# A change to a kernel

A Trainium2 kernel in Tile. Each change is traced through the code before it is run; then its result is given, and at the end why.

## The inputs

From the reference program:

~~~python
D_MODEL = 1024
BATCH = 1
SEQ = 128
DEPTH = 1
DEC_BATCH = 1
DEC_SEQ = 1024
PAST_LEN = 128
GRID_W = 64
POOL_GROUPS = 4
POOL_GROUP_WIDTH = 128
POOL_WIDTH = POOL_GROUPS * POOL_GROUP_WIDTH
POOL_WINDOWS = (2, 4, 8, 16)
LRU_WIDTH = D_MODEL
LRU_HEADS = 16
LRU_HEAD_DIM = LRU_WIDTH // LRU_HEADS
CONV_WIDTH = 4
CONV_LEFT = 2
LRU_C = 8.0
N_EXPERTS = 16
EXPERT_FF = 2048
CAPACITY_FACTOR = 2
N_MOD = 6
IN_WIDTH = POOL_WIDTH + LRU_WIDTH + 2 * D_MODEL
EPS = 1e-6
kernel_name = 'hybrid_pool_rglru_ecmoe_diffusion_step'
_drawn_inputs = setup_inputs
def setup_inputs(seed: int = 0) -> dict:
    key = jax.random.key(seed)
    ks = jax.random.split(key, 32)
    f32 = jnp.float32
    D, P, R, H, Dh, E, F = D_MODEL, POOL_WIDTH, LRU_WIDTH, LRU_HEADS, LRU_HEAD_DIM, N_EXPERTS, EXPERT_FF
    def nrm(k, shape, s):
        return jax.random.normal(k, shape, f32) * s
    a0 = jax.random.uniform(ks[19], (DEPTH, 2, R), f32, 0.9, 0.999)
    return {
        'x_prompt': nrm(ks[0], (BATCH, SEQ, D), 1.0),
        'x_sample': nrm(ks[1], (DEC_BATCH, DEC_SEQ, D), 1.0),
        'state_lru': nrm(ks[2], (DEC_BATCH, DEPTH, 2, R), 0.5),
        'c': nrm(ks[3], (DEC_BATCH, D), 1.0),
        'c_ctx': nrm(ks[4], (D,), 1.0),
        'norm1_g': 1.0 + nrm(ks[5], (DEPTH, D), 0.02),
        'norm2_g': 1.0 + nrm(ks[6], (DEPTH, D), 0.02),
        'final_g': 1.0 + nrm(ks[7], (D,), 0.02),
        'w_mod': nrm(ks[8], (DEPTH, D, N_MOD * D), 0.5 * D ** -0.5),
        'b_mod': nrm(ks[9], (DEPTH, N_MOD * D), 0.02),
        'w_in': nrm(ks[10], (DEPTH, D, IN_WIDTH), D ** -0.5),
        'pool_w': nrm(ks[11], (DEPTH, POOL_GROUPS, POOL_GROUP_WIDTH, POOL_GROUP_WIDTH), POOL_GROUP_WIDTH ** -0.5),
        'pool_scale': 1.0 + nrm(ks[12], (DEPTH, P), 0.02),
        'conv_w': nrm(ks[13], (DEPTH, CONV_WIDTH, R), CONV_WIDTH ** -0.5),
        'conv_b': nrm(ks[14], (DEPTH, R), 0.02),
        'lru_wr': nrm(ks[15], (DEPTH, 2, H, Dh, Dh), Dh ** -0.5),
        'lru_br': nrm(ks[16], (DEPTH, 2, R), 0.02),
        'lru_wi': nrm(ks[17], (DEPTH, 2, H, Dh, Dh), Dh ** -0.5),
        'lru_bi': nrm(ks[18], (DEPTH, 2, R), 0.02),
        'lru_lambda': jnp.log(a0) - jnp.log1p(-a0),
        'w_br_pool': nrm(ks[20], (DEPTH, P, D), P ** -0.5),
        'w_br_lru': nrm(ks[21], (DEPTH, R, D), R ** -0.5),
        'w_out': nrm(ks[22], (DEPTH, D, D), D ** -0.5),
        'router_w': nrm(ks[23], (DEPTH, D, E), D ** -0.5),
        'exp_w1': nrm(ks[24], (DEPTH, E, D, F), D ** -0.5),
        'exp_w3': nrm(ks[25], (DEPTH, E, D, F), D ** -0.5),
        'exp_w2': nrm(ks[26], (DEPTH, E, F, D), F ** -0.5),
    }
def setup_inputs(seed=0):
    import zlib
    import numpy as np
    out = dict(_drawn_inputs(seed))
    spreads = {}
    factors = {'state_lru': 6.698,
     'norm1_g': 3.91,
     'norm2_g': 8.0,
     'final_g': 7.812,
     'pool_scale': 8.0,
     'lru_br': 8.0,
     'lru_bi': 7.358,
     'conv_b': 3.486}
    for name, (base, spread) in spreads.items():
        noise = np.random.default_rng([zlib.crc32(name.encode()), seed]).standard_normal(out[name].shape)
        drawn = base * np.exp(spread * noise) if base else spread * noise
        out[name] = jnp.asarray(drawn.astype(out[name].dtype))
    for name, factor in factors.items():
        out[name] = (out[name] * factor).astype(out[name].dtype)
    return out
~~~

## The kernel

This version passes the check below. Parts that the changes do not touch are left out, as marked.

~~~python
from contextlib import ExitStack
import concourse.bass as bass
import concourse.tile as tile
from concourse import mybir
from concourse._compat import with_exitstack
from concourse.masks import make_identity
F32 = mybir.dt.float32
F32R = mybir.dt.float32r
BF16 = mybir.dt.bfloat16
I32 = mybir.dt.int32
U32 = mybir.dt.uint32
AF = mybir.ActivationFunctionType
OP = mybir.AluOpType
# ... lines 14 to 16 left out
P = 128
D = 1024
KD = D // P
SP = 128
SL = 1024
T = SP + SL
NT = T // P
CH = 384
NCH = T // CH
PW = 512
KP = PW // P
E = 16
# ... lines 29 to 32 left out
S = CAP + PCAP
EPS = 1e-6
LW = 1161
LT = 1158
# ... lines 37 to 40 left out
def hybrid_step_kernel(ctx: ExitStack, tc: tile.TileContext, x_prompt, x_sample, state_lru, c, c_ctx,
# ... lines 42 to 45 left out
    V, A, G, PE, SY = nc.vector, nc.scalar, nc.gpsimd, nc.tensor, nc.sync
    def x_rows(i):
        return x_prompt[0] if i == 0 else x_sample[0, (i - 1) * P:i * P, :]
    const = ctx.enter_context(tc.tile_pool(name="const", bufs=1))
    dram = ctx.enter_context(tc.tile_pool(name="dram", bufs=1, space=DRAM))
    tpp = ctx.enter_context(tc.tile_pool(name="tpp", bufs=2, space=PSUM))
    ctx.enter_context(tc.manual_schedule())
    def tp_tile():
        return tpp.tile([P, 512], F32, name="tp")
    yh_d = dram.tile([KD, P, T], F32R, name="yh_d")
    yl_d = dram.tile([KD, P, T], F32R, name="yl_d")
    m_d = dram.tile([KD, P, T], F32, name="m_d")
    g2_d = dram.tile([KD, P, T], F32, name="g2_d")
    rows_d = dram.tile([8, D], F32, name="rows_d")
    hn_d = dram.tile([T, D], F32, name="hn_d")
    x3_d = dram.tile([SL, D], F32, name="x3_d")
    wstk = ExitStack()
    wp = wstk.enter_context(tc.tile_pool(name="wp", bufs=4, side="right"))
    p1 = ExitStack()
# ... lines 65 to 70 stand in the diff
        return bass.AP(tensor=ap.tensor, offset=ap.offset, ap=[[P, n], [1, P]])
    IA, ofs = {}, 0
    for nm, ap, n in (("c", c, 8), ("ctx", c_ctx, 8), ("n1", norm1_g, 8), ("n2", norm2_g, 8),
# ... lines 74 to 90 stand in the diff
        return col_a[:, IA[nm] + j:IA[nm] + j + 1]
    def cb(nm, j):
        return col_b[:, IB[nm] + j:IB[nm] + j + 1]
    lamc = col_a[:, IA["lam"]:IA["lam"] + 16]
    nk = const.tile([P, 16], F32, name="nk")
    pk = const.tile([P, 16], F32, name="pk")
    l_a = ini.tile([P, 16], F32, name="l_a")
    l_e = ini.tile([P, 16], F32, name="l_e")
    l_z = ini.tile([P, 16], F32, name="l_z")
    l_q = ini.tile([P, 16], F32, name="l_q")
    def softplus():
        A.activation(l_a, lamc, AF.Abs)
        A.activation(l_e, l_a, AF.Exp, scale=-1.0)
        V.tensor_scalar(l_z, l_e, 2.0, None, op0=OP.add)
        V.reciprocal(l_z, l_z)
        V.tensor_tensor(l_z, l_e, l_z, op=OP.mult)
        V.tensor_tensor(l_q, l_z, l_z, op=OP.mult)
        V.tensor_scalar(l_a, l_q, 1.0 / 17.0, 1.0 / 15.0, op0=OP.mult, op1=OP.add)
        for n in (13, 11, 9, 7, 5, 3, 1):
            V.tensor_tensor(l_a, l_a, l_q, op=OP.mult)
            V.tensor_scalar(l_a, l_a, 1.0 / n, None, op0=OP.add)
        V.tensor_tensor(l_a, l_a, l_z, op=OP.mult)
        V.tensor_scalar(l_e, lamc, -1.0, 0.0, op0=OP.mult, op1=OP.max)
        V.scalar_tensor_tensor(l_a, l_a, 2.0, l_e, op0=OP.mult, op1=OP.add)
        V.tensor_scalar(pk, l_a, 8.0, None, op0=OP.mult)
        V.tensor_scalar(nk, l_a, -8.0, None, op0=OP.mult)
    def rms(ss, tag, n):
# ... lines 118 to 120 left out
        def go(s, which=(0, 1)):
# ... lines 122 to 127 left out
            V.tensor_tensor(q[:, s], q[:, s], v[:, s], op=OP.mult)
            V.tensor_tensor(q[:, s], q[:, s], r[:, s], op=OP.add)
            V.tensor_scalar(q[:, s], q[:, s], 0.5, None, op0=OP.mult)
            V.reciprocal(r[:, s], q[:, s])
        return r, go
    modc = const.tile([P, 3, 2, 16], F32, name="modc")
    s1 = const.tile([P, 2, KD], F32, name="s1")
    modcol = const.tile([P, 8, KD], F32, name="modcol")
    st_c = const.tile([P, 2, KD], F32, name="st_c")
    ss1 = const.tile([P, NT], F32, name="ss1")
    ss2 = const.tile([P, NT], F32, name="ss2")
    ss3 = const.tile([P, NT], F32, name="ss3")
    rs1, go1 = rms(ss1, "a", NT)
    rs2, go2 = rms(ss2, "b", NT)
    rs3, go3 = rms(ss3, "c", NT)
    pa = ExitStack()
# ... lines 144 to 161 stand in the diff
        PE.matmul(out, whi, xlo, start=False, stop=False)
        PE.matmul(out, wlo, xhi, start=False, stop=last)
    hn_hi = big.tile([P, KD, T], F32R, name="hn_hi", tag="H1")
    hn_lo = big.tile([P, KD, T], F32R, name="hn_lo", tag="H2")
    wm = w_mod[0]
    pmod = ExitStack()
    mrp = pmod.enter_context(tc.tile_pool(name="mrp", bufs=1, side="right"))
    def mod_cols(g, a0, na, mrow):
        t = tp_tile()
        for a in range(na):
            PE.transpose(t[:, 4 * a:4 * a + 4], mrow[:, a * P:(a + 1) * P], ident[:4, :4])
        tv = t[:, :4 * na].rearrange("p (a r) -> p a r", r=4)
        bm = col_b[:, IB["bm"] + g * 16 + a0:IB["bm"] + g * 16 + a0 + na]
        mtmp = mrp.tile([P, na, 2], F32, name="mtmp", bufs=2)
        V.tensor_tensor(mtmp, tv[:, :, 0:2], bm[:, :, None].to_broadcast([P, na, 2]), op=OP.add)
        V.tensor_tensor(modc[:, g, :, a0:a0 + na].rearrange("p z a -> p a z"), tv[:, :, 2:4], mtmp, op=OP.add)
# ... lines 178 to 198 stand in the diff
            need.append((i, w[:, c0:c0 + P], KP if kind == "bp" else KD, P))
    raws, spl = {}, {}
    issued = [0]
# ... lines 202 to 209 stand in the diff
    def do_split(n):
# ... lines 211 to 219 stand in the diff
        for k in range(kt):
            mm3(a3[:, ch, :CH], hi[:, k, :], lo[:, k, :], xh[:, k, cs], xl[:, k, cs], k == 0, k == kt - 1)
            if hook is not None:
                hook(k)
    def dense(w, kt, xh, xl):
        a3 = acc_tile()
        for ch in range(NCH):
            dense_chunk(a3, w, kt, xh, xl, ch)
# ... lines 228 to 246 stand in the diff
    tpb = tp_tile()
    PE.transpose(tpb[:, :n_b], par_b[:n_b], ident[:n_b, :n_b])
    V.tensor_copy(col_b[:, :n_b], tpb[:, :n_b])
# ... lines 250 to 346 stand in the diff
    sgp = psg.enter_context(tc.tile_pool(name="sgp", bufs=2))
    lw = ExitStack()
    lp = lw.enter_context(tc.tile_pool(name="lp", bufs=1))
    vpad = lp.tile([P, LW], F32, name="vpad")
    for a, b in ((0, 2), (LL, LL + 2), (1156, LW)):
        G.memset(vpad[:, a:b], 0.0)
    graw = lp.tile([P, 4, P], F32, name="graw")
    G.memset(graw, 0.0)
    LR = {}
    def load_gates(j):
        for m, w in enumerate((lru_wr, lru_wi)):
            for h in range(2):
                SY.dma_start(graw[h * 64:(h + 1) * 64, 2 * m:2 * m + 2, h * 64:(h + 1) * 64],
                             w[0, :, 2 * j + h].rearrange("z d e -> d z e"))
    def v_evac(a3):
        A.copy(vpad[:, 2:2 + SP], a3[:, 0, :SP])
        A.copy(vpad[:, 132:132 + 256], a3[:, 0, SP:CH])
        A.copy(vpad[:, 388:388 + 768].rearrange("p (a b) -> p a b", a=2), a3[:, 1:3, :CH])
    def conv(j):
        vc = lp.tile([P, LT], F32, name="vc", bufs=2)
        V.tensor_scalar(vc, vpad[:, 2:2 + LT], ca("cw", 16 + j), ca("cb", j), op0=OP.mult, op1=OP.add)
        for k, o in ((0, 0), (1, 1), (3, 3)):
            V.scalar_tensor_tensor(vc, vpad[:, o:o + LT], ca("cw", 8 * k + j), vc, op0=OP.mult, op1=OP.add)
        vhi = lp.tile([P, LT], F32R, name="vhi")
        vlo = lp.tile([P, LT], F32R, name="vlo")
        V.tensor_copy(vhi, vc)
        G.tensor_tensor(vlo, vc, vhi.bitcast(F32), op=OP.subtract)
        ghi = lp.tile([P, 4, P], F32R, name="ghi")
        glo = lp.tile([P, 4, P], F32R, name="glo")
        V.tensor_copy(ghi, graw)
        V.tensor_tensor(glo, graw, ghi.bitcast(F32), op=OP.subtract)
        if j + 1 < KD:
            load_gates(j + 1)
        LR[j] = (vc, vhi, vlo, ghi, glo)
    def gates(j):
        vc, vhi, vlo, ghi, glo = LR[j]
        gt = []
        for m in range(4):
            a3 = acc_tile()
            for ch in range(3):
                cs = slice(ch * 386, (ch + 1) * 386)
                mm3(a3[:, ch, :386], ghi[:, m, :], glo[:, m, :], vhi[:, cs], vlo[:, cs], True, True)
            r = lp.tile([P, LT], F32, name="gate", bufs=5)
# ... lines 390 to 395 stand in the diff
            A.activation(t, gt[z], AF.Tanh, scale=pk[:, 8 * z + j:8 * z + j + 1])
            tt.append(t)
        for z in range(2):
            A.activation(gt[z], gt[z], AF.Exp, scale=nk[:, 8 * z + j:8 * z + j + 1])
            q = lp.tile([P, LT], F32, name="lq", bufs=1)
            A.activation(q, gt[z], AF.Square)
            V.scalar_tensor_tensor(tt[z], q, 1.0, tt[z], op0=OP.add, op1=OP.mult)
        for z in range(2):
            G.tensor_tensor(gt[2 + z], gt[2 + z], vc, op=OP.mult)
        for z in range(2):
            A.activation(tt[z], tt[z], AF.Sqrt)
            V.tensor_tensor(gt[2 + z], gt[2 + z], tt[z], op=OP.mult)
        LR[j] = (gt, tt)
    def scans(j):
        gt, tt = LR.pop(j)
        for z in range(2):
            for n, (a, b) in enumerate(((0, SP), (LL, LL + SL))):
                init = 0.0 if n == 0 else cb("state", 8 * z + j)
                o, aa, uu = (t[:, a:b] for t in (tt[z], gt[z], gt[2 + z]))
                if z:
                    o, aa, uu = o[:, ::-1], aa[:, ::-1], uu[:, ::-1]
                V.tensor_tensor_scan(o, aa, uu, init, op0=OP.mult, op1=OP.add)
        V.tensor_copy(st_c[:, 0, j:j + 1], tt[0][:, SP - 1:SP])
        V.tensor_copy(st_c[:, 1, j:j + 1], tt[1][:, 0:1])
        yh = lp.tile([P, T], F32R, name="yh", tag="lq", bufs=1)
        yl = lp.tile([P, T], F32R, name="yl", tag="gate", bufs=5)
        for a, b, o in ((0, SP, 0), (LL, LL + SL, SP)):
            n = b - a
            V.tensor_tensor(tt[0][:, a:b], tt[0][:, a:b], tt[1][:, a:b], op=OP.add)
            V.tensor_copy(yh[:, o:o + n], tt[0][:, a:b])
            G.tensor_tensor(yl[:, o:o + n], tt[0][:, a:b], yh[:, o:o + n].bitcast(F32), op=OP.subtract)
        G.dma_start(yh_d[j], yh)
        G.dma_start(yl_d[j], yl)
# ... lines 429 to 432 left out
    PADT = PADL + 144
    pool_sb = {}
    def pool_setup():
        dp = pdp.enter_context(tc.tile_pool(name="dp", bufs=1, reuse_waits="tile"))
        pool_sb["dp"] = dp
        yp = dp.tile([P, 2, KP, T], F32R, name="yp", tag="D")
        pool_sb["yh"], pool_sb["yl"] = yp[:, 0], yp[:, 1]
        pp = pool_sb["pool"] = ppk.enter_context(tc.tile_pool(name="pp", bufs=1, reuse_waits="tile"))
        pool_sb["pad"] = ppad = pp.tile([P, PADT], F32, name="ppad")
# ... lines 442 to 447 stand in the diff
                for q in range(w // 2):
# ... lines 449 to 460 stand in the diff
        pro = ppad[:, PADL + 8:PADL + 8 + SP]
        A.copy(pro, a3[:, 0, :SP])
        A.copy(lat[:, 0:4], a3[:, 0, SP:CH].rearrange("p (r c) -> p r c", c=GW))
        for q in range(2):
            A.copy(lat[:, 4 + 6 * q:10 + 6 * q], a3[:, 1 + q, :CH].rearrange("p (r c) -> p r c", c=GW))
        cur, a, b = ppad, 0, PADT
        bufs = [pp.tile([P, PADT], F32, name=f"pw{i}") for i in range(2)]
        for n in range(g + 1):
            nx = bufs[n % 2]
            l, r = (1, 0) if n == 0 else (1 << (n - 1), 1 << (n - 1))
            V.tensor_tensor(nx[:, a + l:b - r], cur[:, a:b - r - l], cur[:, a + l + r:b], op=OP.add)
            cur, a, b = nx, a + l, b - r
        pl = bufs[(g + 1) % 2][:, :T]
        cl = cur[:, :PADL].rearrange("p (r c) -> p r c", c=80)[:, :, 8:8 + GW]
        cp = cur[:, PADL + 8:PADL + 8 + SP]
        pll = pl[:, SP:].rearrange("p (r c) -> p r c", c=GW)
        icb = pool_sb["icl"][:, g, None, :].to_broadcast([P, 16, GW])
        V.tensor_tensor(pll, cl, icb, op=OP.mult)
# ... lines 479 to 484 stand in the diff
        V.tensor_tensor(plo, pl, ph.bitcast(F32), op=OP.subtract)
        pool_sb[g] = (pl, ph, plo)
    def pool_mm(g):
        pl, ph, plo = pool_sb[g]
        a3 = acc_tile()
        for ch in range(NCH):
            cs = slice(ch * CH, (ch + 1) * CH)
            mm3(a3[:, ch, :CH], pool_sb["pwh"][:, g, :], pool_sb["pwl"][:, g, :], ph[:, cs], plo[:, cs], True, True)
        A.activation(pl.rearrange("p (a b) -> p a b", a=3), a3[:, :, :CH], AF.Copy, scale=cb("ps", g))
        V.tensor_copy(pool_sb["yh"][:, g, :], pl)
        G.tensor_tensor(pool_sb["yl"][:, g, :], pl, pool_sb["yh"][:, g, :].bitcast(F32), op=OP.subtract)
    mod_ps = {}
    def mod_block(q, h, w):
        t = mod_ps.setdefault(q, tp_tile() if h == 0 else None)
        hi, lo = w
        for k in range(4):
            kk = 4 * h + k
            PE.matmul(t[:, :256], cond[:, kk, :], hi[:, k, :], start=kk == 0, stop=False)
            PE.matmul(t[:, :256], cond[:, kk, :], lo[:, k, :], start=False, stop=kk == KD - 1)
        if h:
            mrow = mrp.tile([4, 256], F32, name="mrow", bufs=2)
            A.copy(mrow, t[:4, :256])
            later.append([5, lambda: mod_cols(1 + q // 8, 2 * (q % 8), 2, mrow)])
    def mod_rows():
        for z in range(2):
            V.tensor_copy(modcol[:, z, :], modc[:, 1, z, :8])
            V.scalar_tensor_tensor(modcol[:, 2 + z, :], modc[:, 2, z, :8], 1.0, col_a[:, IA["n2"]:IA["n2"] + KD],
# ... lines 512 to 522 stand in the diff
        return g
    g1s = {}
    late = []
# ... lines 526 to 542 stand in the diff
            d[0] -= 1
            if d[0] <= 0:
# ... lines 545 to 560 stand in the diff
            a3 = dense(w, KP, pool_sb["yh"], pool_sb["yl"])
        elif kind == "bl":
            a3 = acc_tile()
            hi, lo = w
            for ch in range(NCH):
                cs = slice(ch * CH, (ch + 1) * CH)
                for k in range(KD):
                    PE.matmul(a3[:, ch, :CH], hi[:, k, :], y_hi[:, k, cs], start=k == 0, stop=False)
                    PE.matmul(a3[:, ch, :CH], lo[:, k, :], y_hi[:, k, cs], start=False, stop=False)
            for ch in range(NCH):
                cs = slice(ch * CH, (ch + 1) * CH)
                for k in range(KD):
                    PE.matmul(a3[:, ch, :CH], hi[:, k, :], y_lo[:, k, cs], start=False, stop=k == KD - 1)
        else:
            a3 = dense(w, KD, hn_hi, hn_lo)
        for f in late:
            f()
# ... lines 578 to 603 stand in the diff
            G.dma_start(m_d[j], g1s.pop(j))
        else:
            g = sgp.tile([P, T], F32, name="sg")
            m = sgp.tile([P, T], F32, name="sg")
            G.dma_start(g, g2_d[j])
# ... lines 609 to 622 stand in the diff
    pw = ExitStack()
    acc2 = pw.enter_context(tc.tile_pool(name="acc2", bufs=6, space=PSUM))
# ... lines 625 to 642 stand in the diff
    x2p = route.tile([P, D], F32, name="x2p")
    lg = route.tile([P, NT, E], F32, name="lg")
    pgv = route.tile([P, 2], F32, name="pgv")
    pgf = route.tile([P, 2], F32, name="pgf")
    pgi = route.tile([P, 2], I32, name="pgi")
    lgv = route.tile([P, E], F32, name="lgv")
    lgi = route.tile([P, E], I32, name="lgi")
    lgn = route.tile([P, E], I32, name="lgn")
    mx = route.tile([P, NT], F32, name="mx")
# ... lines 652 to 654 left out
    G.iota(iof, pattern=[[1, P]], base=1, channel_multiplier=0, allow_small_or_imprecise_dtypes=True)
    sp = ctx.enter_context(tc.tile_pool(name="sp", bufs=1, side="right"))
# ... lines 657 to 661 left out
    gt = sp.tile([P, 8, E], BF16, name="gt")
    eq = sp.tile([P, 8, E], BF16, name="eq")
    sta = sp.tile([P, 8, E], F32, name="sta")
    stb = sp.tile([P, 8, E], F32, name="stb")
    for n in range(15):
        for j in range(4):
            G.memset(bits[:, n, j:j + 1], j << (28 - 2 * n))
    G.memset(th, 0.0)
    G.memset(met, 1.0)
    prk = ExitStack()
# ... lines 672 to 696 stand in the diff
        ps = acc2.tile([P, 512], F32, name="a2")
        ts = slice(i * P, (i + 1) * P)
        for k in range(KD):
            mm3_t(ps, mg_hi[:, k, ts], mg_lo[:, k, ts], wo_hi[:, k, hs], wo_lo[:, k, hs], k == 0, k == KD - 1)
            for f in mid if k == 3 else ():
                f()
        tmp = tk.tile([P, 512], F32, name="tmp", bufs=1)
        V.tensor_tensor(tmp, ps, g1r[z][:, hs], op=OP.mult)
        (G if z else V).tensor_tensor(x2s[i][:, hs], x2s[i][:, hs], tmp, op=OP.add)
    def mm3_t(out, xhi, xlo, whi, wlo, first, last):
        PE.matmul(out, xhi, whi, start=first, stop=False)
        PE.matmul(out, xlo, whi, start=False, stop=False)
        PE.matmul(out, xhi, wlo, start=False, stop=last)
# ... lines 710 to 716 left out
        A.activation(hns[i], x2s[i], AF.Square, accum_out=ss2[:, i:i + 1])
# ... lines 718 to 721 left out
        V.tensor_tensor(hn, hn, mrows[z][1], op=OP.add)
# ... lines 723 to 749 left out
        V.tensor_reduce(m, l, axis=AX.X, op=OP.max)
# ... lines 751 to 754 left out
        V.tensor_reduce(m, l, axis=AX.X, op=OP.add)
# ... lines 756 to 762 left out
    G.iota(iop, pattern=[[0, 1]], base=1, channel_multiplier=1, allow_small_or_imprecise_dtypes=True)
    V.tensor_scalar(tri, iof, iop, None, op0=OP.is_lt)
    upto = route.tile([P, P], BF16, name="upto")
    V.tensor_scalar(upto, iof, iop, None, op0=OP.is_ge)
# ... lines 767 to 778 left out
    def first_rank(i, a, b, c):
# ... lines 780 to 785 left out
        if a <= i < b:
            s = slice(i * P, (i + 1) * P)
            V.scalar_tensor_tensor(beat[:, s], arow[:, s], m, tri, op0=OP.is_equal, op1=OP.mult,
                                   accum_out=wins[:, i, 3:4])
# ... lines 790 to 836 left out
        for n, src in enumerate((pval, pixf)):
# ... lines 838 to 845 left out
        V.tensor_scalar(pgf, pgf, 1.0, None, op0=OP.add)
    later = []
# ... lines 848 to 907 left out
    raw, hl = {}, {}
    def load_chunk(n):
        if n < NC:
            r = ew.tile([P, 8, 256], F32, name="raw", bufs=RB)
# ... lines 912 to 915 left out
            hl[n] = (ew.tile([P, 8, 256], F32R, name="hi", bufs=HB), ew.tile([P, 8, 256], BF16, name="lo", bufs=HB))
            A.copy(hl[n][0], raw[n])
    def split_lo(n, m=6):
        if 0 <= n < NC:
            hi, lo = hl[n]
# ... lines 921 to 935 left out
    def x_fetch(src, idx, tag="xg"):
        xg = ew.tile([P, D], F32, name="xg", tag=tag, bufs=2 if tag == "rows" else 1)
        G.indirect_dma_start(out=xg, out_offset=None, in_=src,
                             in_offset=bass.IndirectOffsetOnAxis(ap=idx, axis=0))
# ... lines 940 to 958 left out
    V.tensor_reduce(rank, wins, axis=AX.X, op=OP.add)
    V.tensor_scalar(rank, rank, 1.0, None, op0=OP.add)
# ... lines 961 to 970 left out
    ep = pe.enter_context(tc.tile_pool(name="ep", bufs=1, reuse_waits="tile"))
# ... lines 972 to 990 left out
        V.tensor_tensor(gt, l8, tb, op=OP.is_gt)
        V.tensor_tensor(eq, l8, tb, op=OP.is_equal)
# ... lines 993 to 1004 left out
        V.scalar_tensor_tensor(stb, stb, float(CAP), stb, op0=OP.is_le, op1=OP.mult)
        V.tensor_tensor(slo, sta, stb, op=OP.add)
# ... lines 1007 to 1025 left out
    def x_parts(xf, eng=G):
# ... lines 1027 to 1033 left out
    def products(ws, x2, xb, first, last, step=None):
        for a, w, k0 in ws:
            for r in range(2):
                for k in range(8):
                    kk = k0 + k
# ... lines 1039 to 1042 left out
        for a, w, k0 in ws:
            for r in range(2):
                for k in range(8):
                    kk = k0 + k
# ... lines 1047 to 1061 left out
        G.indirect_dma_start(out=x3_d[:, :], out_offset=bass.IndirectOffsetOnAxis(ap=lgi[:, e:e + 1], axis=0),
                             in_=rows, in_offset=None, compute_op=OP.add)
    def finish_prompt(g):
# ... lines 1065 to 1070 left out
        for h in range(2):
            hs = slice(h * 512, (h + 1) * 512)
# ... lines 1073 to 1077 left out
        for h in range(2):
            hs = slice(h * 512, (h + 1) * 512)
# ... lines 1080 to 1090 left out
    for e in range(E):
# ... lines 1092 to 1095 left out
        for fb in range(4):
            hs = []
# ... lines 1098 to 1127 left out
            hf = ep.tile([P, 4, 2 * S], F32R, name=f"hh{fb}")
# ... lines 1129 to 1172 left out
    A.dma_start(fg, bass.AP(tensor=final_g.tensor, offset=final_g.offset, ap=[[0, P], [1, D]]))
# ... lines 1174 to 1178 left out
            x3s[i] = ew.tile([P, 8, 256], F32, name="raw", bufs=RB).rearrange("p a b -> p (a b)")[:, :D]
# ... lines 1180 to 1182 left out
            os[i] = ew.tile([P, 8, 256], F32R, name="hi", bufs=HB).rearrange("p a b -> p (a b)")[:, :D].bitcast(F32)
# ... lines 1184 to 1199 left out
def kernel(**inputs):
# ... lines 1201 to 1207 left out
    for name in _INS:
        a = _np.ascontiguousarray(inputs[name])
        arrays[f"in_{name}_dram"] = a
        args.append(nc.dram_tensor(f"in_{name}_dram", a.shape, _mybir.dt.from_np(a.dtype), kind="ExternalInput").ap())
    for i, (shape, dtype) in enumerate(_OUTS):
        dt = _mybir.dt.from_np(_np.dtype(dtype))
        args.append(nc.dram_tensor(f"out_{i}_dram", shape, dt, kind="ExternalOutput").ap())
# ... lines 1215 to 1218 left out
~~~

## The check

Each version is built for the chip and then run in the instruction-level simulator with its race detector on. The run must end, and the outputs must be finite and agree with the reference within bounds. A version can fail by a data race, a semaphore race, a deadlock, NaN or inf, wrong values, a read of memory that it has not written, or a refusal by the build. The simulator fills memory that was never written with NaN and refuses most reads of bytes that still belong to an earlier tile. Tile gives a tile its slot at its first write; tiles of one tag take their slots in the order in which the code first writes them, while other ready work may be reordered; a deadlock over slots is found when the kernel is built.

## Change 1, to the kernel above

~~~diff
--- before.py
+++ after.py
@@ -65,6 +65,8 @@
     big = p1.enter_context(tc.tile_pool(name="big", bufs=1))
     pst = ExitStack()
     ini = pst.enter_context(tc.tile_pool(name="ini", bufs=1))
+    ident = const.tile([P, P], F32, name="ident")
+    make_identity(nc, ident)
     par_a = ini.tile([P, P], F32, name="par_a")
     par_b = ini.tile([P, P], F32, name="par_b")
     def flat(ap, n):
@@ -74,17 +76,15 @@
                                      ("cw", conv_w, 32), ("cb", conv_b, 8), ("br", lru_br, 16),
                                      ("bi", lru_bi, 16), ("lam", lru_lambda, 16)):
         IA[nm] = ofs
-        A.dma_start(par_a[ofs:ofs + n], flat(ap, n))
+        (A if nm in ("c", "ctx", "n1", "n2") else G).dma_start(par_a[ofs:ofs + n], flat(ap, n))
         ofs += n
     n_a = ofs
     IB, ofs = {}, 0
     for nm, ap, n in (("state", state_lru, 16), ("bm", b_mod, 48), ("ps", pool_scale, 4)):
         IB[nm] = ofs
-        A.dma_start(par_b[ofs:ofs + n], flat(ap, n))
+        G.dma_start(par_b[ofs:ofs + n], flat(ap, n))
         ofs += n
     n_b = ofs
-    ident = const.tile([P, P], F32, name="ident")
-    make_identity(nc, ident)
     col_a = const.tile([P, P], F32, name="col_a")
     col_b = const.tile([P, P], F32, name="col_b")
     def ca(nm, j):
@@ -144,18 +144,19 @@
     acc = pa.enter_context(tc.tile_pool(name="acc", bufs=2, space=PSUM))
     def acc_tile():
         return acc.tile([P, 3, 512], F32, name="a3")
-    def split(raw):
-        hi = wp.tile([P, 1024], F32R, name="hi")
-        lo = wp.tile([P, 1024], F32R, name="lo")
+    def split(raw, to=None, eng=V):
+        hi, lo = to if to else [wp.tile([P, 1024], F32R, name=n) for n in ("hi", "lo")]
         sh = list(raw.shape[1:])
         h, l = hi, lo
         if len(sh) == 2:
             h = hi[:, :sh[0] * sh[1]].rearrange("p (a b) -> p a b", a=sh[0])
             l = lo[:, :sh[0] * sh[1]].rearrange("p (a b) -> p a b", a=sh[0])
         A.copy(h, raw)
-        V.tensor_tensor(l, raw, h.bitcast(F32), op=OP.subtract)
+        eng.tensor_tensor(l, raw, h.bitcast(F32), op=OP.subtract)
         return h, l
-    def raw_tile():
+    def raw_tile(i=None):
+        if i is not None and i < HEAD and i % 6 < 3:
+            return xsp.tile([P, 1024], F32, name="araw", bufs=3)
         return wp.tile([P, 1024], F32, name="raw", bufs=3)
     def mm3(out, whi, wlo, xhi, xlo, first, last):
         PE.matmul(out, whi, xhi, start=first, stop=False)
@@ -178,21 +179,29 @@
     seq = []
     for j in range(8):
         seq += [("v", j), ("g2", j)]
-    seq += [("g1", 0), ("p", 0), ("p", 1), ("p", 2), ("p", 3), ("g1", 1), ("bp", 0), ("bp", 1)]
-    for j in range(2, 8):
+    seq.insert(-1, ("g1", 0))
+    seq += [("p", 0), ("p", 1), ("p", 2), ("p", 3), ("g1", 1), ("bp", 0), ("bp", 1)]
+    for j in range(2, 6):
         seq += [("g1", j), ("bp", j)]
+    seq += [("g1", 6), ("g1", 7), ("bp", 6), ("bp", 7)]
     full = [("v", 0), ("v", 1), ("g2", 0), ("g2", 1)]
     for n, jb in enumerate(seq[4:]):
         full.append(jb)
         if n < 32:
             full.append(("m", n))
-    seq = full + [("bl", j) for j in range(8)]
+    head = [("a", n) for n in range(8)] + [("v", 0), ("v", 1)] + [("a", n) for n in range(8, 16)]
+    seq = head + full[2:] + [("bl", j) for j in range(8)]
+    HEAD, AR = len(head), 6
     first = {"v": 512, "p": 0, "g1": 1536, "g2": 2560, "bp": 0, "bl": 0}
     need = []
     for i, (kind, j) in enumerate(seq):
         if kind == "m":
             q, h = divmod(j, 2)
             need.append((i, wm[h * 512:(h + 1) * 512, 2048 + q * 256:2048 + (q + 1) * 256], 4, 256))
+        elif kind == "a":
+            g, k = divmod(j, 8)
+            need.append((i, wm[k * P:(k + 1) * P, :2 * D].rearrange("p (z f) -> p z f", z=2)
+                         [:, :, g * 512:(g + 1) * 512], 2, 512))
         else:
             w = w_br_pool[0] if kind == "bp" else w_br_lru[0] if kind == "bl" else w_in[0]
             c0 = first[kind] + j * P
@@ -202,8 +211,8 @@
     def issue(n):
         while issued[0] < min(n, len(need)):
             i, w, kt, nc_ = need[issued[0]]
-            v = raw_tile()[:, :kt * nc_].rearrange("p (k f) -> p k f", k=kt)
-            SY.dma_start(v, w.rearrange("(k p) f -> p k f", p=P))
+            v = raw_tile(i)[:, :kt * nc_].rearrange("p (k f) -> p k f", k=kt)
+            SY.dma_start(v, w if seq[i][0] == "a" else w.rearrange("(k p) f -> p k f", p=P))
             raws[i] = v
             issued[0] += 1
     done_split = [0]
@@ -211,9 +220,13 @@
         while done_split[0] < min(n, len(seq)):
             i = done_split[0]
             issue(i + 1)
-            spl[seq[i]] = split(raws.pop(i))
+            if i < 8 and i % 2:
+                spl[seq[i]] = raws.pop(i)
+            else:
+                spl[seq[i]] = split(raws.pop(i), vsp[seq[i][1]] if seq[i] in head[8:10] else None,
+                                    G if seq[i][0] == "a" and i % 2 else V)
             done_split[0] += 1
-            issue(i + 3)
+            issue(i + (AR if i + AR < HEAD else 3))
     def dense_chunk(a3, w, kt, xh, xl, ch, hook=None):
         hi, lo = w
         cs = slice(ch * CH, (ch + 1) * CH)
@@ -228,19 +241,28 @@
         return a3
     p0 = ExitStack()
     xsp = p0.enter_context(tc.tile_pool(name="xsp", bufs=1))
-    xs = xsp.tile([P, NT, D], F32, name="xs")
+    xs = xsp.tile([P, NT + 3, D], F32, name="xs")
     junk = xsp.tile([P, D], F32, name="junk")
-    wraw = []
-    def load_wm(q):
-        r = xsp.tile([P, 1024], F32, name="wraw", bufs=7)
-        SY.dma_start(r, wm[(q // 2) * P:(q // 2 + 1) * P, (q % 2) * 1024:(q % 2 + 1) * 1024])
-        wraw.append(r)
-    def load_x(i):
-        SY.dma_start(xs[:, i, :], x_rows(i))
-    for q in range(7):
-        load_wm(q)
-    mp = [acc_tile(), acc_tile()]
-    wsp = [split(wraw[q]) for q in range(2)]
+    vsp = [[xsp.tile([P, 1024], F32R, name=f"v{n}{j}") for n in ("h", "l")] for j in range(2)]
+    for i in range(NT):
+        SY.dma_start(xs[:, i + 3, :], x_rows(i))
+    issue(AR)
+    def sq1(g):
+        for i in range(3 * g, 3 * g + 3):
+            A.activation(junk, xs[:, i + 3, :], AF.Square, accum_out=ss1[:, i:i + 1])
+    def norm1(g):
+        for i in range(3 * g, 3 * g + 3):
+            V.tensor_scalar(xs[:, i + 3, :], xs[:, i + 3, :], rs1[:, i:i + 1], None, op0=OP.mult)
+    zer = ini.tile([P, P], F32, name="zer")
+    G.memset(zer, 0.0)
+    cond = mrp.tile([P, KD, P], F32R, name="cond")
+    for k in range(KD):
+        V.tensor_copy(cond[:, k, :], zer)
+    sq1(0)
+    sq1(1)
+    go1(slice(0, 6))
+    norm1(0)
+    norm1(1)
     tpa = tp_tile()
     PE.transpose(tpa[:, :n_a], par_a[:n_a], ident[:n_a, :n_a])
     A.copy(col_a[:, :n_a], tpa[:, :n_a])
@@ -250,97 +272,114 @@
     sil = mrp.tile([P, 2, KD], F32, name="sil")
     A.activation(sil[:, 0, :], col_a[:, IA["ctx"]:IA["ctx"] + KD], AF.Silu)
     A.activation(sil[:, 1, :], col_a[:, IA["c"]:IA["c"] + KD], AF.Silu)
-    zer = ini.tile([P, P], F32, name="zer")
-    G.memset(zer, 0.0)
-    cond = mrp.tile([P, KD, P], F32R, name="cond")
-    for k in range(KD):
-        V.tensor_copy(cond[:, k, :], zer)
+    sil4 = mrp.tile([P, KD, 4], F32, name="sil4")
+    G.memset(sil4, 0.0)
     for z in range(2):
         V.tensor_copy(cond[:, :, z], sil[:, z, :])
+        V.tensor_copy(sil4[:, :, z], sil[:, z, :])
     for z in range(2):
         V.tensor_tensor(cond[:, :, 2 + z], sil[:, z, :], cond[:, :, z].bitcast(F32), op=OP.subtract)
-    def sq1(g):
-        for i in range(3 * g, 3 * g + 3):
-            A.activation(junk, xs[:, i, :], AF.Square, accum_out=ss1[:, i:i + 1])
-    def norm1(g):
-        go1(slice(3 * g, 3 * g + 3))
-        for i in range(3 * g, 3 * g + 3):
-            V.tensor_scalar(xs[:, i, :], xs[:, i, :], rs1[:, i:i + 1], None, op0=OP.mult)
-    for q in range(2 * KD):
-        k, h = divmod(q, 2)
-        hi, lo = wsp[q] if q < 2 else split(wraw[q])
-        if q + 7 < 2 * KD:
-            load_wm(q + 7)
-        if q == 1:
-            for i in range(3):
-                load_x(i)
-        if q == 10:
-            sq1(0)
-        if q == 13:
-            norm1(0)
-        for n in range(2):
-            ch = 2 * h + n
-            o = mp[ch // 3][:, ch % 3, :]
-            PE.matmul(o, cond[:, k, :], hi[:, n * 512:(n + 1) * 512], start=k == 0, stop=False)
-            PE.matmul(o, cond[:, k, :], lo[:, n * 512:(n + 1) * 512], start=False, stop=k == KD - 1)
-        if q == 9:
-            issue(2)
-            for i in range(3, NT):
-                load_x(i)
-    def hn_cols(ch, k):
-        cs = slice(ch * CH, (ch + 1) * CH)
+    xv = xs[:, :NT].rearrange("p i d -> p (i d)").rearrange("p (g k t) -> p k g t", g=3, k=KD)
+    def x_cols1(g, h):
+        t = acc_tile()
+        for i in range(3):
+            for k in range(4):
+                kk = 4 * h + k
+                PE.transpose(t[:, i, k * P:(k + 1) * P], xs[:, 3 * g + 3 + i, kk * P:(kk + 1) * P], ident)
+        o = xv[:, 4 * h:4 * h + 4, g].rearrange("p k (i t) -> p i k t", i=3)
+        v = t.rearrange("p i (k t) -> p i k t", k=4)
+        if h:
+            A.copy(o, v)
+        else:
+            V.tensor_copy(o, v)
+    def hn_cols(k):
+        for x, z in ((xv[:, k, 0, :SP], 0), (xv[:, k, 0, SP:], 1), (xv[:, k, 1:], 1)):
+            V.tensor_scalar(x, x, s1[:, z, k:k + 1], modc[:, 0, z, k:k + 1], op0=OP.mult, op1=OP.add)
+        A.copy(hn_hi[:, k, :].rearrange("p (g t) -> p g t", g=3), xv[:, k])
+    def hn_low(k):
+        (G if k % 4 == 3 else V).tensor_tensor(
+            hn_lo[:, k, :].rearrange("p (g t) -> p g t", g=3), xv[:, k],
+            hn_hi[:, k, :].bitcast(F32).rearrange("p (g t) -> p g t", g=3), op=OP.subtract)
+    mps = {}
+    def mod_first(g, k):
+        if k == 0:
+            mps[g] = [tp_tile(), tp_tile()]
+        w = spl.pop(("a", 8 * g + k))
+        if g == 0 and k % 2:
+            for z in range(2):
+                PE.matmul(mps[g][z][:4], sil4[:, k, :], w[:, z, :], start=False, stop=k == KD - 1)
+            return
+        hi, lo = w
+        for w in (hi, lo):
+            for z in range(2):
+                PE.matmul(mps[g][z][:4], cond[:, k, :4], w[:, z, :], start=w is hi and k == 0, stop=w is lo and k == KD - 1)
+    def mod_second(g):
+        mrow = xsp.tile([P, D], F32, name="mrow1", tag="junk")[:4].rearrange("p (z f) -> p z f", z=2)
+        A.copy(mrow[:, 0, :], mps[g][0][:4])
+        V.tensor_copy(mrow[:, 1, :], mps[g][1][:4])
         t = tp_tile()
-        for q in range(3):
-            PE.transpose(t[:, q * P:(q + 1) * P], xs[:, 3 * ch + q, k * P:(k + 1) * P], ident)
-        f = xsp.tile([P, CH], F32, name="hf", bufs=2)
-        for a, b, z in ([(0, SP, 0), (SP, CH, 1)] if ch == 0 else [(0, CH, 1)]):
-            sc, bi = s1[:, z, k:k + 1], modc[:, 0, z, k:k + 1]
-            if k % 3:
-                A.activation(f[:, a:b], t[:, a:b], AF.Identity, bias=bi, scale=sc)
-            else:
-                V.tensor_scalar(f[:, a:b], t[:, a:b], sc, bi, op0=OP.mult, op1=OP.add)
-        if k % 3:
-            V.tensor_copy(hn_hi[:, k, cs], f)
-        else:
-            A.copy(hn_hi[:, k, cs], f)
-        (G if k % 3 == 2 else V).tensor_tensor(hn_lo[:, k, cs], f, hn_hi[:, k, cs].bitcast(F32), op=OP.subtract)
-    mrow = xsp.tile([4, 2048], F32, name="mrow")
-    for n in range(4):
-        src = mp[n // 3][:4, n % 3, :]
-        if n % 2:
-            V.tensor_copy(mrow[:, n * 512:(n + 1) * 512], src)
-        else:
-            A.copy(mrow[:, n * 512:(n + 1) * 512], src)
-    mod_cols(0, 0, 16, mrow)
-    for z in range(2):
-        V.scalar_tensor_tensor(s1[:, z, :], modc[:, 0, z, 8:], 1.0, col_a[:, IA["n1"]:IA["n1"] + KD],
-                               op0=OP.add, op1=OP.mult)
+        for a in range(8):
+            PE.transpose(t[:, 4 * a:4 * a + 4], mrow[:, a // 4, (a % 4) * P:(a % 4 + 1) * P], ident[:4, :4])
+        tv = t[:, :32].rearrange("p (b a r) -> p b a r", b=2, r=4)
+        for b in range(2):
+            bm = col_b[:, IB["bm"] + 8 * b + 4 * g:IB["bm"] + 8 * b + 4 * g + 4]
+            mtmp = mrp.tile([P, 4, 2], F32, name="mtmp1", bufs=2)
+            V.tensor_tensor(mtmp, tv[:, b, :, 0:2], bm[:, :, None].to_broadcast([P, 4, 2]), op=OP.add)
+            V.tensor_tensor(modc[:, 0, :, 8 * b + 4 * g:8 * b + 4 * g + 4].rearrange("p z a -> p a z"),
+                            tv[:, b, :, 2:4], mtmp, op=OP.add)
+        for z in range(2):
+            V.scalar_tensor_tensor(s1[:, z, 4 * g:4 * g + 4], modc[:, 0, z, 8 + 4 * g:12 + 4 * g], 1.0,
+                                   col_a[:, IA["n1"] + 4 * g:IA["n1"] + 4 * g + 4], op0=OP.add, op1=OP.mult)
+    def dense_v(j, k):
+        hi, lo = spl["v", j]
+        for ch in range(NCH):
+            cs = slice(ch * CH, (ch + 1) * CH)
+            mm3(va[j][:, ch, :CH], hi[:, k, :], lo[:, k, :], hn_hi[:, k, cs], hn_lo[:, k, cs], k == 0, k == KD - 1)
+    sq1(2)
+    go1(slice(6, 9))
+    x_cols1(0, 0)
+    x_cols1(0, 1)
     do_split(2)
+    norm1(2)
+    x_cols1(1, 0)
+    x_cols1(1, 1)
+    do_split(4)
+    mod_first(0, 0)
+    mod_first(0, 1)
+    x_cols1(2, 0)
+    x_cols1(2, 1)
+    for k in range(2, KD):
+        do_split(min(2 * k + 1, 9))
+        mod_first(0, k)
+    mod_second(0)
+    va = [acc_tile(), acc_tile()]
+    hn_cols(0)
+    hn_cols(1)
+    hn_low(0)
+    do_split(10)
+    done = 0
     for k in range(KD):
-        hn_cols(0, k)
-        if k == 2:
-            sq1(1)
+        if k == 3:
+            mod_second(1)
+            hn_cols(4)
+        elif k + 2 < KD:
+            hn_cols(k + 2)
+        if k == 3:
+            hn_cols(5)
+        if k + 1 < KD:
+            hn_low(k + 1)
+        m = (2, 5, 8)[min(k, 2)]
+        do_split(10 + m)
+        for j in range(2):
+            dense_v(j, k)
+        while done < m:
+            mod_first(1, done)
+            done += 1
         if k == 5:
-            norm1(1)
-    va = [acc_tile(), acc_tile()]
-    def dense_v(j, ch, hook=None):
-        dense_chunk(va[j], spl["v", j], KD, hn_hi, hn_lo, ch, hook)
-    def hook1(k):
-        hn_cols(1, k)
-        if k == 2:
-            sq1(2)
-        if k == 5:
-            norm1(2)
-    dense_v(0, 0, hook1)
-    dense_v(1, 0)
-    dense_v(0, 1, lambda k: hn_cols(2, k))
-    do_split(4)
-    dense_v(1, 1)
-    dense_v(0, 2)
-    dense_v(1, 2)
+            softplus()
+    do_split(HEAD + 2)
     spl.pop(("v", 0))
     spl.pop(("v", 1))
-    softplus()
     p0.close()
     pst.close()
     psg = ExitStack()
@@ -390,6 +429,9 @@
             A.activation(r.rearrange("p (a b) -> p a b", a=3), a3[:, :, :386], AF.Sigmoid,
                          bias=ca("br" if m < 2 else "bi", 8 * (m % 2) + j))
             gt.append(r)
+        LR[j] = (vc, gt)
+    def gates_rest(j):
+        vc, gt = LR[j]
         tt = []
         for z in range(2):
             t = lp.tile([P, LT], F32, name="lt", bufs=2)
@@ -442,6 +484,8 @@
         G.memset(ppad, 0.0)
         pool_sb["icl"] = icl = pp.tile([P, 4, GW], F32, name="icl")
         pool_sb["icp"] = icp = pp.tile([P, 4, P], F32, name="icp")
+        pwr = pp.tile([P, 4, P], F32, name="pwr", tag="ph")
+        SY.dma_start(pwr, pool_w[0].rearrange("g c d -> c g d"))
         for g, w in enumerate(WINDOWS):
             for t, n in ((icl, GW), (icp, P)):
                 G.memset(t[:, g, :], 1.0 / w)
@@ -449,12 +493,9 @@
                     G.memset(t[:, g, q:q + 1], 1.0 / (q + w // 2))
                 for q in range(n - w // 2 + 1, n):
                     G.memset(t[:, g, q:q + 1], 1.0 / (n - q + w // 2))
-        pwr = pp.tile([P, 4, P], F32, name="pwr", tag="ph")
-        G.dma_start(pwr, pool_w[0].rearrange("g c d -> c g d"))
-        pool_sb["pwh"] = pwh = pp.tile([P, 4, P], F32R, name="pwh")
-        pool_sb["pwl"] = pwl = pp.tile([P, 4, P], F32R, name="pwl")
-        V.tensor_copy(pwh, pwr)
-        V.tensor_tensor(pwl, pwr, pwh.bitcast(F32), op=OP.subtract)
+        pool_sb["pwr"] = pwr
+        pool_sb["pwh"] = pp.tile([P, 4, P], F32R, name="pwh")
+        pool_sb["pwl"] = pp.tile([P, 4, P], F32R, name="pwl")
     def pool_evac(g, a3):
         pp, ppad = pool_sb["pool"], pool_sb["pad"]
         lat = ppad[:, :PADL].rearrange("p (r c) -> p r c", c=80)[:, :, 8:8 + GW]
@@ -479,6 +520,10 @@
         V.tensor_tensor(pll, pll, lat, op=OP.subtract)
         V.tensor_tensor(pl[:, :SP], cp, pool_sb["icp"][:, g, :], op=OP.mult)
         V.tensor_tensor(pl[:, :SP], pl[:, :SP], pro, op=OP.subtract)
+        if g == 0:
+            pwr, pwh, pwl = (pool_sb[n] for n in ("pwr", "pwh", "pwl"))
+            V.tensor_copy(pwh, pwr)
+            V.tensor_tensor(pwl, pwr, pwh.bitcast(F32), op=OP.subtract)
         ph = pp.tile([P, T], F32R, name="ph", tag="ph")
         plo = pp.tile([P, T], F32R, name="plo")
         V.tensor_copy(ph, pl)
@@ -512,11 +557,19 @@
                                    op0=OP.add, op1=OP.mult)
             V.tensor_copy(modcol[:, 4 + z, :], modc[:, 1, z, 8:])
             V.tensor_copy(modcol[:, 6 + z, :], modc[:, 2, z, 8:])
+        later.append([2, mod_rows_out])
+    def mod_rows_out():
         t = tp_tile()
         PE.transpose(t[:64, :P], modcol.rearrange("p a b -> p (a b)"), ident)
         mr = mrp.tile([64, P], F32, name="mr", bufs=1)
         A.copy(mr, t[:64, :P])
         SY.dma_start(rows_d.rearrange("r (j q) -> (r j) q", q=P), mr)
+    def states():
+        t = tp_tile()
+        PE.transpose(t[:16, :P], st_c.rearrange("p a b -> p (a b)"), ident)
+        sto = mrp.tile([64, P], F32, name="mr", bufs=1)[:16]
+        A.copy(sto, t[:16, :P])
+        SY.dma_start(new_state.rearrange("a b z (j q) -> (a b z j) q", q=P), sto)
     def gate_evac(a3):
         g = sgp.tile([P, T], F32, name="sg")
         A.activation(g.rearrange("p (a b) -> p a b", a=3), a3[:, :, :CH], AF.Sigmoid)
@@ -526,17 +579,21 @@
     later = []
     load_gates(0)
     v_evac(va[0])
+    conv(0)
     for j in range(2):
-        do_split(5 + j)
-        conv(j)
-        if j:
-            scans(0)
+        do_split(HEAD + 1 + j)
         a3 = dense(spl.pop(("g2", j)), KD, hn_hi, hn_lo)
+        if j == 0:
+            v_evac(va[1])
         A.dma_start(g2_d[j], gate_evac(a3))
         if j == 0:
-            v_evac(va[1])
-        gates(j)
-    for i in range(4, len(seq)):
+            gates(0)
+            conv(1)
+            do_split(HEAD + 4)
+            gates_rest(0)
+        else:
+            scans(0)
+    for i in range(HEAD + 2, len(seq)):
         kind, j = seq[i]
         do_split(i + 4)
         for d in list(later):
@@ -545,16 +602,13 @@
                 d[1]()
                 later.remove(d)
         if kind == "bl" and j == 0:
-            y_lo = big.tile([P, KD, T], F32R, name="y_lo", tag="H1")
-            for ch in range(NCH):
-                cs = slice(ch * CH, (ch + 1) * CH)
-                G.dma_start(y_lo[:, :, cs], yl_d[:, :, cs].rearrange("k p t -> p k t"))
             mg_hi = pool_sb["dp"].tile([P, KD, T], F32R, name="mg_hi", tag="D")
             mg_lo = big.tile([P, KD, T], F32R, name="mg_lo", tag="H2")
         if kind == "m":
             mod_block(j // 2, j % 2, spl.pop((kind, j)))
             if j == 31:
-                later.append([6, mod_rows])
+                later.append([4, mod_rows])
+                later.append([5, states])
             continue
         w = spl.pop((kind, j))
         if kind == "bp":
@@ -578,26 +632,39 @@
         late = []
         if kind == "v":
             v_evac(a3)
+            gates(j - 1)
             conv(j)
-            scans(j - 1)
+            do_split(i + 5)
+            gates_rest(j - 1)
         elif kind == "p":
             pool_evac(j, a3)
             late.append(lambda j=j: pool_mm(j))
         elif kind == "g1":
             g1s[j] = gate_evac(a3)
             if j == 0:
-                scans(KD - 1)
-                lw.close()
-                pool_setup()
+                scans(KD - 2)
+                gates(KD - 1)
+                do_split(i + 5)
+                gates_rest(KD - 1)
             if j == 3:
                 ppk.close()
                 yhp = pyh.enter_context(tc.tile_pool(name="yhp", bufs=1, reuse_waits="tile"))
                 y_hi = yhp.tile([P, KD, T], F32R, name="y_hi")
                 for k in range(KD):
                     G.dma_start(y_hi[:, k, :], yh_d[k])
+            if j == KD - 1:
+                y_lo = big.tile([P, KD, T], F32R, name="y_lo", tag="H1")
+                for ch in range(NCH):
+                    cs = slice(ch * CH, (ch + 1) * CH)
+                    G.dma_start(y_lo[:, :, cs], yl_d[:, :, cs].rearrange("k p t -> p k t"))
         elif kind == "g2":
             A.dma_start(g2_d[j], gate_evac(a3))
-            gates(j)
+            if j < KD - 1:
+                scans(j - 1)
+            else:
+                scans(j)
+                lw.close()
+                pool_setup()
         elif kind == "bp":
             gv = g1s[j].rearrange("p (a b) -> p a b", a=3)
             V.tensor_tensor(gv, gv, a3[:, :, :CH], op=OP.mult)
@@ -609,14 +676,17 @@
             G.dma_start(m, m_d[j])
             gv = g.rearrange("p (a b) -> p a b", a=3)
             V.tensor_tensor(gv, gv, a3[:, :, :CH], op=OP.mult)
-            V.tensor_tensor(g, g, m, op=OP.add)
-            A.copy(mg_hi[:, j, :], g)
-            V.tensor_tensor(mg_lo[:, j, :], g, mg_hi[:, j, :].bitcast(F32), op=OP.subtract)
-    t = tp_tile()
-    PE.transpose(t[:16, :P], st_c.rearrange("p a b -> p (a b)"), ident)
-    sto = sgp.tile([P, T], F32, name="sg")[:16, :P]
-    A.copy(sto, t[:16, :P])
-    SY.dma_start(new_state.rearrange("a b z (j q) -> (a b z j) q", q=P), sto)
+            def merged(n, g=g, m=m, j=j):
+                if n == 0:
+                    V.tensor_tensor(g, g, m, op=OP.add)
+                    A.copy(mg_hi[:, j, :], g)
+                else:
+                    V.tensor_tensor(mg_lo[:, j, :], g, mg_hi[:, j, :].bitcast(F32), op=OP.subtract)
+            if j < KD - 1:
+                merged(0)
+                merged(1)
+    def row(r):
+        return bass.AP(tensor=rows_d.tensor, offset=rows_d.offset + r * D, ap=[[0, P], [1, D]])
     pyh.close()
     pa.close()
     wop = pyh.enter_context(tc.tile_pool(name="wop", bufs=1, reuse_waits="tile"))
@@ -625,18 +695,30 @@
     wo_hi = wop.tile([P, KD, D], F32R, name="wo_hi")
     wo_lo = big.tile([P, KD, D], F32R, name="wo_lo", tag="H1")
     wos = []
-    for k in range(4):
-        wos.append(raw_tile())
-        SY.dma_start(wos[k], w_out[0, k * P:(k + 1) * P, :])
-    for k in range(KD):
-        for h in range(2):
-            hs = slice(h * 512, (h + 1) * 512)
-            A.copy(wo_hi[:, k, hs], wos[k][:, hs])
-            (G if k % 4 == 3 else V).tensor_tensor(wo_lo[:, k, hs], wos[k][:, hs], wo_hi[:, k, hs].bitcast(F32),
-                                                   op=OP.subtract)
-        if k + 4 < KD:
-            wos.append(raw_tile())
-            SY.dma_start(wos[k + 4], w_out[0, (k + 4) * P:(k + 5) * P, :])
+    def load_wo(n):
+        h, q = divmod(n, 4)
+        wos.append(raw_tile().rearrange("p (k f) -> p k f", k=2))
+        SY.dma_start(wos[n], w_out[0, 2 * q * P:2 * (q + 1) * P, h * 512:(h + 1) * 512]
+                     .rearrange("(k p) f -> p k f", p=P))
+    for n in range(3):
+        load_wo(n)
+    g1r, mrows = {1: wop.tile([P, D], F32, name="g1r1")}, {}
+    G.dma_start(g1r[1], row(1))
+    x2s = {}
+    for i in (1, 2):
+        x2s[i] = sgp.tile([P, T], F32, name="sg")[:, :D]
+        G.dma_start(x2s[i], x_rows(i))
+    for n in range(8):
+        if n in (1, 2):
+            merged(n - 1)
+        h, q = divmod(n, 4)
+        for k in range(2):
+            hi = wo_hi[:, 2 * q + k, h * 512:(h + 1) * 512]
+            A.copy(hi, wos[n][:, k])
+            (G if (n, k) in ((1, 1), (3, 1), (5, 1), (7, 1)) else V).tensor_tensor(
+                wo_lo[:, 2 * q + k, h * 512:(h + 1) * 512], wos[n][:, k], hi.bitcast(F32), op=OP.subtract)
+        if n + 3 < 8:
+            load_wo(n + 3)
     pmod.close()
     wstk.close()
     route = ctx.enter_context(tc.tile_pool(name="route", bufs=1, side="right"))
@@ -672,25 +754,20 @@
     rk = prk.enter_context(tc.tile_pool(name="rk", bufs=1, side="right", reuse_waits="tile"))
     ptk = ExitStack()
     tk = ptk.enter_context(tc.tile_pool(name="tk", bufs=2, side="right", reuse_waits="tile"))
-    def row(r):
-        return bass.AP(tensor=rows_d.tensor, offset=rows_d.offset + r * D, ap=[[0, P], [1, D]])
     rw = tk.tile([P, KD, E], F32, name="rw", bufs=1)
     SY.dma_start(rw, router_w[0].rearrange("(k p) e -> p k e", p=P))
-    g1r, mrows = {}, {}
     def load_mrows(z):
         mrows[z] = [tk.tile([P, D], F32, name=n, bufs=1) for n in ("s2r", "t2r")]
         for n in range(2):
             SY.dma_start(mrows[z][n], row(2 + 2 * n + z))
-    for z in (1, 0):
-        g1r[z] = tk.tile([P, D], F32, name=f"g1r{z}", bufs=1)
-        SY.dma_start(g1r[z], row(z))
     load_mrows(1)
-    x2s = {}
+    g1r[0] = tk.tile([P, D], F32, name="g1r0", bufs=1)
+    SY.dma_start(g1r[0], row(0))
     SY.dma_start(x2p, x_rows(0))
     def project(i, h, mid=()):
         z = 1 if i else 0
         hs = slice(h * 512, (h + 1) * 512)
-        if h == 0:
+        if h == 0 and i not in x2s:
             x2s[i] = x2p if i == 0 else sgp.tile([P, T], F32, name="sg")[:, :D]
             if i:
                 SY.dma_start(x2s[i], x_rows(i))
~~~

### Trace

1. The hunks, in order.
- Identity built earlier; parameter loads moved to the G queue (par_a, par_b).
- `split` takes a target and an engine; `raw_tile(i)` uses tag araw (3 slots) or raw (3 slots).
- `seq` gains 16 "a" jobs in a head of 18; `need` gains their [P, 2, 512] pieces.
- `issue` and `do_split` get a lookahead of 6, with four items kept raw.
- Prologue: xs grows to 12 rows, vsp holds v0/v1, wraw goes away.
- New `x_cols1`, `hn_cols`, `hn_low`, `mod_first`, `mod_second`, `dense_v` and the k loop that drives them (tp, a3, modc, s1, hn_hi, hn_lo).
- `gates` divided into `gates` and `gates_rest`; pool weights loaded on SY and split in `pool_evac(0)`.
- `mod_rows` divided, `states` added, the delays in `later` changed.
- Main loop starts at HEAD + 2; scans and gates move; y_lo loads at g1 7.
- `merged`, `load_wo`, g1r and x2s rearranged for the output projection.

2. Job list. `head` is a0..a7 at 0..7, v0 and v1 at 8 and 9, a8..a15 at 10..17. `full[2:]` starts with g2 0 at 18 and g2 1 at 19, so the loop from HEAD + 2 = 20 starts at v2. `seq[4:]` before the "m" insertion has 12 + 1 + 4 + 1 + 2 + 8 + 4 = 32 entries, so m0..m31 all appear and m31 comes directly before bl 0. The counts close.

3. Raw slots. `issue(6)` puts items 0, 1, 2 in araw and 3, 4, 5 in raw. Splitting 0 frees its slot for item 6. Item 1 is kept: `spl[seq[i]] = raws.pop(i)`. Does the refill wait on something that comes later? `do_split(4)` issues items 7 and 8 into araw. Taking free slots, 7 can use item 2's; 8 then needs item 1, released by `mod_first(0, 1)`, which stands a few lines below. That PE work needs item 1's load, already issued, and the split of item 0; neither depends on item 8. SY would wait on PE and PE not on SY, so no cycle shows across the queues. How the builder treats a release that stands later under `manual_schedule` is not printed; no fault can be claimed there. The later refills behave alike: item 10 needs item 3, read by `mod_first(0, 3)`; item 11 needs item 5, already loaded.

4. PSUM groups in `mod_first`. The two z outputs are separate tp tiles, hence separate banks. At k = 0 the hi matmul starts each tile. For g = 0 and odd k, sil4 times the raw w runs with `start=False`, and k = 7 stops. The Trainium skill's PSUM page says that a matmul without `first_mm` adds where the bit is set; each bank was started on the same four partitions and 512 columns, so the sum is right. Columns 2 and 3 of sil4 are zeros from `G.memset(sil4, 0.0)`, while the full activation stands in columns 0 and 1; the later sum of columns 0:2 and 2:4 is consistent. This closes.

5. tp slots. `mps[g]` holds both slots; `mod_second` asks for a third tile, but both copies to mrow come before its first transpose write. This closes.

6. In-place rearrangement of xs. `xv` covers rows 0..8 and x sits in rows 3..11. Group 0 writes three rows' worth, 0..2, and reads 3..5. Group 1 writes 3..5 after group 0 was transposed, and group 2 writes 6..8 after group 1 was. `norm1(2)` touches rows 9..11. The layout closes.

7. Which columns of s1 and modc exist when `hn_cols` reads them? `mod_second(0)` writes `s1[:, z, 4 * g:4 * g + 4]`, columns 0..3, and modc[:, 0, :, 0:4] plus 8:12. Columns 4..7 come only from `mod_second(1)`. Before the loop `hn_cols(0)` and `hn_cols(1)` run.
- k = 0: `elif k + 2 < KD` gives `hn_cols(2)`; m = 2, a8 and a9 are multiplied.
- k = 1: `hn_cols(3)`; m = 5.
- k = 2: the first test `k == 3` is false and 4 < 8, so `hn_cols(4)` runs. It precedes this trip's `mod_first(1, 5..7)`, so group 1 is not even complete.
- k = 3: `mod_second(1)`, then `hn_cols(4)` again, then `hn_cols(5)`.

8. Does anything else fill those columns before trip 2? s1 is a const tile, and its old full-width write `V.scalar_tensor_tensor(s1[:, z, :], ...)` was removed. modc group 0 was filled by `mod_cols(0, 0, 16, mrow)`, also removed; the remaining `mod_cols` calls use groups 1 and 2. Therefore `V.tensor_scalar(x, x, s1[:, z, k:k + 1], modc[:, 0, z, k:k + 1], ...)` with k = 4 takes both scalars from bytes never written. The simulator has NaN there. Data dependences cannot order this read after `mod_second(1)`, since that write follows it in the code.

9. Could the second call at k = 3 repair it? `hn_cols` works in place: `x` is both input and output. NaN times a number stays NaN, and even finite values would be modulated twice. hn_hi[:, 4, :] then feeds every dense product over `hn_hi`. There is no repair.

10. Deferred jobs. `later.append([5, lambda: mod_cols(...)])` is unchanged, while m31 now adds `[4, mod_rows]` where 6 stood. Both are decremented from bl 0 on: `mod_rows` fires at bl 3, `mod_cols(2, 14, 2)` at bl 4. `mod_rows` copies `modc[:, 2, z, 8:]`, including columns 14 and 15, before their only writer. This is a second unwritten read, much later. `mod_rows_out` then fires at bl 5, before `row(...)` is read.

11. LRU order. v2 runs gates(1), conv(2), gates_rest(1), and g2 2 runs scans(1). g2 6 runs scans(5), g1 0 runs scans(6), gates(7) and gates_rest(7), and g2 7 runs scans(7) before `lw.close()`. `conv(j)` overwrites vhi and ghi after `gates(j-1)` used them, and vc has two slots. `states` fires at bl 4, after all of st_c. These close.

12. Weighing. Slot reuse in step 3 shows no cycle. Two faults are certain on every schedule: `hn_cols(4)` at k = 2, and `mod_rows` ahead of the last `mod_cols`. The first is met in the prologue. The forecast is a read of never-written s1 and modc columns; if that read is not itself refused, it surfaces as NaN.

Verdict before the run: it reads memory that it has not written, or goes out of bounds (chance of passing: 3 in 100).

### Result

The version read memory that it had not written, or went out of bounds.

~~~text
RuntimeError: Attempt to read data for sbuf tensor s1_109 (id: 18) accessed memory that's uninitialized
~~~

## Trying a fix

Steps 7 and 8 found this: the refused sbuf tensor s1_109 is s1, whose column 4 hn_cols(4) reads at k = 2, before mod_second(1). That early call must go. Step 10's slip needs mending too: mod_rows, delay 4, must follow mod_cols, delay 5.

~~~diff
--- before.py
+++ after.py
@@ -363,5 +363,5 @@
             mod_second(1)
             hn_cols(4)
-        elif k + 2 < KD:
+        elif k != 2 and k + 2 < KD:
             hn_cols(k + 2)
         if k == 3:
@@ -608,5 +608,5 @@
             mod_block(j // 2, j % 2, spl.pop((kind, j)))
             if j == 31:
-                later.append([4, mod_rows])
+                later.append([5, mod_rows])
                 later.append([5, states])
             continue
~~~

Each k now gets hn_cols once, columns 4 and 5 after mod_second(1), and hn_low(3) still finds column 3. At bl 4 the list runs mod_cols, mod_rows, states in that order; mod_rows_out then fires at bl 6, before row(1) is read. No tile is added. The build had already passed, so a deadlock is unlikely; a race or wrong value hidden behind the first refusal is the remaining risk. Chance of passing: 86 in 100.

The patched version passed the check.

The run confirms the two edits together, in the simulator; the patched version was not run on a chip. The first edit cures the reported fault: each block is modulated once, after its scalars exist. The delay of `mod_rows` was not tested alone, so the run does not prove that hunk; the code does support it. What is given up is the call of `hn_cols(4)` in trip 2, and `mod_rows` now fires one `bl` job later than in the change; the rest of the change stays.

## Why change 1 failed

The deciding rule is the check's: a version can fail by a read of memory that it has not written, as this `V.tensor_scalar` does, and a read that precedes its writer in the code gets no dependence on it. Before the change, `mod_cols(0, 0, 16, mrow)` and the full-width write of `s1` both stood ahead of every `hn_cols`. The same rule covers `mod_rows`, which the old delay of 6 kept behind the last `mod_cols`; no run reached that second fault.

A chip would be harmed as well, by the code alone: leftover bytes would scale and shift the block, a second modulation would follow, and every dense product over `hn_hi` would take it in (not run).

The trace in hindsight. The forecast before the run was right, by the true cause; steps 7 and 8 decided it. Step 1 is only loose where it says that the parameter loads moved to the G queue, since `c`, `ctx`, `n1` and `n2` stay on A.

The second fault, in step 10, is real in the code, but the failing run stopped before it.

Step 3 left the builder's handling of slots open. The failing run got as far as a simulated read, and the patched version, with the same slot pattern there, passed, so that doubt closes.

To carry over. When a full-width write is divided into groups inside a software-pipelined loop, list for each trip which columns exist and compare them with the column the lookahead reads. Recount delayed jobs against the last writer of what they read.
